# A change to a kernel

A Trainium2 kernel in raw Bass. Each change is traced through the code before it is run; then its result is given, and at the end why.

## The inputs

From the reference program:

~~~python
D_MODEL = 1024
BATCH = 1
SEQ = 2048
DEPTH = 1
DEC_BATCH = 8
DEC_SEQ = 8
PAST_LEN = 4096
PAGE_SIZE = 128
SSM_WIDTH = D_MODEL // 2
SSM_GROUP = 16
N_SSM_GROUPS = SSM_WIDTH // SSM_GROUP
SSM_STATE = 64
ATTN_WIDTH = D_MODEL - SSM_WIDTH
HEAD_DIM = 64
N_HEADS = ATTN_WIDTH // HEAD_DIM
N_KV_HEADS = 2
GQA = N_HEADS // N_KV_HEADS
KV_WIDTH = N_KV_HEADS * HEAD_DIM
IN_WIDTH = SSM_WIDTH + ATTN_WIDTH + 2 * KV_WIDTH
WINDOW = 128
BLOCK = 128
NUM_BUCKETS = 32
MAX_DISTANCE = 128
N_EXPERT_GROUPS = 4
EXPERTS_PER_GROUP = 4
N_EXPERTS = N_EXPERT_GROUPS * EXPERTS_PER_GROUP
TOP_K = 2
D_EXPERT = 256
N_MOD = 6
EPS = 1e-6
NEG_INF = -1e30
kernel_name = "hymba_s5_swa_sink_hmoe_decode_step"
~~~

The reference program's inputs, by name, type and shape:

~~~text
x_prompt: float32 [1, 2048, 1024]
x_sample: float32 [8, 8, 1024]
cache_k: float32 [1, 8, 128, 2, 64]
cache_v: float32 [1, 8, 128, 2, 64]
state_ssm_re: float32 [1, 8, 32, 64]
state_ssm_im: float32 [1, 8, 32, 64]
c_prompt: float32 [1, 1024]
c_sample: float32 [8, 1024]
rel_bias_table: float32 [32, 8]
w_ada: float32 [1, 1024, 6144]
b_ada: float32 [1, 6144]
g_pre_mix: float32 [1, 1024]
g_post_mix: float32 [1, 1024]
g_pre_ffn: float32 [1, 1024]
g_post_ffn: float32 [1, 1024]
w_in: float32 [1, 1024, 1280]
ssm_lam_re: float32 [1, 32, 64]
ssm_lam_im: float32 [1, 32, 64]
ssm_log_dt: float32 [1, 32]
ssm_b_re: float32 [1, 32, 64, 16]
ssm_b_im: float32 [1, 32, 64, 16]
ssm_c_re: float32 [1, 32, 16, 64]
ssm_c_im: float32 [1, 32, 16, 64]
ssm_d: float32 [1, 512]
w_glu: float32 [1, 512, 512]
b_glu: float32 [1, 512]
attn_sinks: float32 [1, 8]
g_ssm_out: float32 [1, 512]
g_attn_out: float32 [1, 512]
w_out: float32 [1, 1024, 1024]
w_group_router: float32 [1, 1024, 4]
b_group_router: float32 [1, 4]
w_expert_router: float32 [1, 1024, 4, 4]
b_expert_router: float32 [1, 4, 4]
w_exp_gate: float32 [1, 16, 1024, 256]
w_exp_up: float32 [1, 16, 1024, 256]
w_exp_down: float32 [1, 16, 256, 1024]
~~~

## The kernel

This version passes the check below. Parts that the changes do not touch are left out, as marked.

~~~python
import math
from contextlib import ExitStack
import numpy as np
import concourse.bass as bass
from concourse import mybir
F32 = mybir.dt.float32
F32R = mybir.dt.float32r
BF16 = mybir.dt.bfloat16
I32 = mybir.dt.int32
U32 = mybir.dt.uint32
ALU = mybir.AluOpType
ACT = mybir.ActivationFunctionType
AX = mybir.AxisListType
P = 128
D = 1024
KD = D // P
# ... lines 17 to 20 left out
NT = NPT + 1
# ... lines 22 to 27 left out
NG, GC, NST = 32, 16, 64
L = 8
NCH = SEQ // L
WIN = 128
NBUCKET = 32
NH, NKV, GQ = 8, 2, 4
NE, EPG, NEG_ = 16, 4, 4
DE = 256
EPS = 1e-6
MASKED = -1e30
class Semaphores:
# ... lines 39 to 42 left out
    def get(self, name):
        self.held.append(self.nc.alloc_semaphore(name=name))
# ... lines 45 to 51 left out
class Stage:
# ... lines 53 to 58 left out
    def sb(self, name, shape, dt=F32):
        return self.stack.enter_context(self.nc.sbuf_tensor(f"{self.tag}_{name}", shape, dt))
    def ps(self, name, shape, dt=F32):
        return self.stack.enter_context(self.nc.psum_tensor(f"{self.tag}_{name}", shape, dt))
    def sem(self, name):
        return self.top.get(f"{self.tag}_{name}")
    def block(self):
        return self.stack.enter_context(self.nc.Block())
class Routing:
    def place(self, nc, area, at):
        self.area, self.at = area, at
        own = lambda name, a, shape: nc.alloc_sbuf_tensor_at(f"route_{name}", shape, F32, offset=at + a * D * 4)
        self.wgu, self.wd, self.o = own("wgu", 0, [P, 12 * D]), own("wd", 12, [P, 6 * D]), own("o", 18, [P, 2, D])
# ... lines 72 to 75 left out
    def constants(self, s):
        self.first_gu = [s.sem(f"first_gu{e}") for e in range(NSL)]
        self.x2_stored, self.hn_stored = s.sem("x2_stored"), s.sem("hn_stored")
        self.rc, self.before = (s.stack.enter_context(s.nc.sbuf_tensor(f"route_{n}", [P, w], F32, side="right")) for n, w in (("rc", RCW), ("before", P)))
# ... lines 80 to 87 left out
        self.eng, self.sem, self.base, self.n = eng, sem, 0, 0
    def then(self, ins):
        ins.then_inc(self.sem, 1)
        self.n += 1
        self.eng.wait_ge(self.sem, self.base + self.n)
    def mark(self, ins):
        ins.then_inc(self.sem, 1)
        self.n += 1
def three_products(nc, out, hi, lo, w_hi, w_lo, first, final):
    nc.tensor.matmul(out, hi, w_hi, start=first, stop=False)
    nc.tensor.matmul(out, hi, w_lo, start=False, stop=False)
    return nc.tensor.matmul(out, lo, w_hi, start=False, stop=final)
def mod_row(T, row, r=0, n=P):
# ... lines 101 to 131 left out
        hi, lo = (hl[:, :, n, :].rearrange("p b (k n) -> p b k n", k=KD) for n in range(2))
# ... lines 133 to 150 left out
        st = s.sb("st", [P, 4, 4])
# ... lines 152 to 175 left out
        stored = [s.sem("st_even"), s.sem("st_odd")]
        squared, meaned, rooted, rstd_ready = (s.sem(n) for n in ("squared", "meaned", "rooted", "rstd"))
        hn_ready, t_done, moved_a, moved_v = s.sem("hn_ready"), s.sem("t_done"), s.sem("moved_a"), s.sem("moved_v")
        mm_done, out_a, out_v = s.sem("mm_done"), s.sem("out_a"), s.sem("out_v")
        reduced, sins, step, pstep, e_ready, singles = (s.sem(n) for n in ("reduced", "sins", "step", "pstep", "e_ready", "singles"))
# ... lines 181 to 356 left out
            def out(t):
                act.wait_ge(rstd_ready, t + 2 if t else 1)
                if t:
                    act.wait_ge(stored[(t + 1) % 2], (t + 1) // 2 * 16)
                for c, (c0, n) in enumerate(cols):
                    act.wait_ge(mm_done, t * 3 + c + 1)
                    A(proj[:, (t + 1) % 2, c0:c0 + n], ps_m[:, c, 0:n], ACT.Copy, scale=st[:, (t + 1 if t else 0) % 4, 3:4]).then_inc(out_a, 1)
# ... lines 364 to 383 left out
            def split(k):
                act.wait_ge(w_in[k], 16)
                A(whi[:, k, :], raw[k], ACT.Copy, scale=gcol[:, k:k + 1]).then_inc(rounded, 1)
# ... lines 387 to 541 left out
            def ts(out, a, s1, s2, o1, o2):
                then(vec.tensor_scalar(out, a, s1, s2, o1, o2))
            def tt(out, a, b, op):
                then(vec.tensor_tensor(out, a, b, op))
# ... lines 546 to 812 left out
    half = NBUCKET // 2
# ... lines 814 to 823 left out
        self.tab, self.wide, self.hot = s.sb("tab", [NBUCKET + 1, NH]), s.sb("wide", [NBUCKET + 1, NH, P]), s.sb("hot", [NBUCKET + 1, BW])
        self.rows, self.banks = s.sb("rows", [P, NH, BW]), banks
        self.loaded, self.masked, self.widened, self.done, self.moved = (s.sem(n) for n in ("tab_loaded", "masked", "widened", "bias_done", "bias_moved"))
# ... lines 827 to 902 left out
def s5(nc, T, top, cT, first, proj_stored):
    with Stage(nc, top, "s5") as s:
# ... lines 905 to 911 left out
        A, B = s.sb("A", [P, 2, NCH + DB]), s.sb("B", [P, 2, NCH])
# ... lines 913 to 922 left out
        states, y_done, yT_ready, y_flipped, y_out = (s.sem(n) for n in ("states", "y_done", "yT_ready", "y_flipped", "y_out"))
        turned, added, g_ready, a_ready, b_ready, h_ready = (s.sem(n) for n in ("turned", "added", "g_ready", "a_ready", "b_ready", "h_ready"))
# ... lines 925 to 997 left out
        def _(act):
            C = nc.scalar.activation
# ... lines 1000 to 1007 left out
            def before(g):
# ... lines 1009 to 1012 left out
            def out(g):
                act.wait_ge(y_done, g + 1)
                if g >= 2:
                    act.wait_ge(y_flipped, g - 1)
                C(yT[:, g % 2, :], ps_v[:, 0:NCH + DB], ACT.Copy).then_inc(yT_ready, 1)
# ... lines 1018 to 1057 left out
                nc.tensor.matmul(ps_v[:, 0:NCH + DB], R(q, "T"), uT[:, q, :], start=True, stop=False)
# ... lines 1059 to 1185 left out
RG = 32
PIECES = 4
class MixingWeights:
    def __init__(self, held, plan):
# ... lines 1190 to 1193 left out
        at = -(-held.nc.sbuf_base // 32) * 32
        area = sb("area", [P, 2 * (2 + KD), D], F32R)
        plan.place(held.nc, area, at)
        self.hi, self.lo = area[:, 0:2 + KD, :], area[:, 2 + KD:, :]
# ... lines 1198 to 1202 left out
    def keep(self, held):
        sb = held.sb
        self.y, self.at, self.z2 = sb("y", [P, 2, SW]), sb("at", [P, 2, AW]), sb("z2", [P, 2, SW])
# ... lines 1206 to 1221 left out
    def split(self, nc, pool, T, first, early):
        first.results.all_stored(pool)
        nc.gpsimd.memset(self.w_rt[:, :, NR:], 0.0).then_inc(self.padded, 1)
        for r in range(3):
            load_sample_mod(pool, T, self.mod[:, 1, r, :], 2 + r, self.smods)
        self.load_raw(pool, T, 0)
        self.load_raw(pool, T, 1)
        early.clear()
        for k in range(2 + KD):
            pool.wait_ge(self.odd if k % 2 else self.even, (k // 2 + 1) * 16)
            nc.gpsimd.tensor_copy(self.hi[:, k, :], self.raw[:, k % 2, :]).then_inc(self.rounded, 1)
            pool.wait_ge(self.rounded, k + 1)
            for n in range(PIECES):
                c = slice(n * D // PIECES, (n + 1) * D // PIECES)
                last = nc.gpsimd.tensor_tensor(self.lo[:, k, c], self.raw[:, k % 2, c], self.hi[:, k, c].bitcast(F32), ALU.subtract)
            last.then_inc(self.rest, 1)
            pool.wait_ge(self.rest, k + 1)
            if k < KD:
                self.load_raw(pool, T, k + 2)
        self.load(pool, T)
        pool.wait_ge(self.smods, 3 * 2 * DB * 16)
        pool.wait_ge(self.rows_in, 10 * 16)
        pool.wait_ge(self.padded, 1)
# ... lines 1245 to 1257 left out
def attention(nc, T, top, mw, first, early, staging):
# ... lines 1259 to 1261 left out
    with Stage(nc, top, "at") as s:
# ... lines 1263 to 1268 left out
        nm, ds = s.sb("nm", [P, 2, NH]), s.sb("ds", [P, 2, NH])
# ... lines 1270 to 1277 left out
        ps_s, ps_q, ps_t, ps_o = s.ps("ps_s", [P, 4, 512]), s.ps("ps_q", [P, 512]), s.ps("ps_t", [P, 2, 512]), s.ps("ps_o", [P, 512])
# ... lines 1279 to 1416 left out
        def _(dve):
# ... lines 1418 to 1425 left out
            def minima(p, half):
# ... lines 1427 to 1437 left out
                else:
                    k0 = WIN * blocks_of(ORDER[p])[0]
                    dve.wait_ge(sunk, 1)
                    for h in HEADS[half]:
                        at = h % 2 * 2 * WIN
# ... lines 1443 to 1464 left out
            def out(p):
                dve.wait_ge(rden, p + 1)
                dve.wait_ge(attended, p + 1)
                if ORDER[p] == "S":
                    for half, bank in enumerate((ps_o, ps_q)):
                        c = slice(half * NKV, (half + 1) * NKV)
                        last = vec.tensor_tensor(s_o[:, c, :, :].rearrange("p k b d -> p k (b d)"), bank[:, :].rearrange("p (k m) -> p k m", k=NKV),
                                                 rd[:, p % 2, c].unsqueeze(2).broadcast_to([P, NKV, 4 * HD]), ALU.mult)
                    last.then_inc(o_out, 1)
                else:
                    t = ORDER[p]
                    if t >= 2:
                        dve.wait_ge(tile_out[t % 2], t // 2 * 16)
                    vec.tensor_tensor(o[:, t % 2, :].rearrange("p (k g d) -> p k g d", k=NKV, g=GQ), ps_o[:, :].rearrange("p (g k d) -> p k g d", g=GQ, k=NKV),
                                      rd[:, p % 2, :].rearrange("p (k g) -> p k g", k=NKV).unsqueeze(3).broadcast_to([P, NKV, GQ, HD]), ALU.mult).then_inc(o_out, 1)
# ... lines 1480 to 1512 left out
        def _(pe):
# ... lines 1514 to 1544 left out
            def scores(p, half):
# ... lines 1546 to 1556 left out
                else:
                    t = ORDER[p]
                    k0 = WIN * blocks_of(t)[0]
                    for g in range(2):
                        for kv in range(NKV):
                            rows, h = slice(kv * HD, (kv + 1) * HD), kv * GQ + 2 * half + g
                            at = g * 2 * WIN
# ... lines 1564 to 1566 left out
            def turn(p, half):
# ... lines 1568 to 1577 left out
                else:
                    for n, h in enumerate(HEADS[half]):
                        for k in blocks_of(ORDER[p]):
                            at = (n % 2 * 2 + k) * P
# ... lines 1582 to 1639 left out
def mixing(nc, T, top, m, lg, plan, ident):
    with Stage(nc, top, "mx") as s:
        w_rt, b_glu, g_s, g_a, mod = m.w_rt, m.b_glu, m.g_s, m.g_a, m.mod
        y, at, x = m.y, m.at, s.sb("x", [P, 2, D])
# ... lines 1644 to 1651 left out
        st = s.sb("st", [P, 2, 12])
        half = s.sb("half", [P, 2])
# ... lines 1654 to 1657 left out
        S = {n: s.sem(n) for n in names}
# ... lines 1659 to 1665 left out
            def sem(self, name):
                return S[f"{name}_{'odd' if self.par else 'even'}"]
        def run(eng, step, pairs=HALF - 1):
# ... lines 1669 to 1682 left out
        def _(sp):
# ... lines 1684 to 1707 left out
            def step(before2, before, tile, after, after2):
# ... lines 1709 to 1743 left out
        def _(pool):
# ... lines 1745 to 1760 left out
            def step(before2, before, tile, after, after2):
# ... lines 1762 to 1769 left out
        def _(act):
# ... lines 1771 to 1798 left out
            def parts(u):
# ... lines 1800 to 1805 left out
            def step(before2, before, tile, after, after2):
# ... lines 1807 to 1844 left out
        def _(dve):
# ... lines 1846 to 1903 left out
            def step(before2, before, tile, after, after2):
# ... lines 1905 to 1946 left out
        def _(pe):
# ... lines 1948 to 1986 left out
            def route(u):
# ... lines 1988 to 1990 left out
                for k in range(KD):
                    at = k % 4 * RG
# ... lines 1993 to 1999 left out
            def step(before2, before, tile, after, after2):
# ... lines 2001 to 2026 left out
            fold(Tile(0, LAST - 1))
            route(Tile(0, LAST))
            fold(Tile(0, LAST))
# ... lines 2030 to 2035 stand in the diff
assert (NE - 3) % NSL == 1 and (NE - 2) % NSL == 2 and (NE - 1) % NSL == 0
LAG = 3
AHEAD = 2
# ... lines 2039 to 2044 stand in the diff
    RC[_n] = (_at, _w)
    _at += _w
# ... lines 2047 to 2058 stand in the diff
    E16 = [P, NT, NE]
    with Stage(nc, top, "ex") as s:
        rc, before = plan_in.rc, plan_in.before
        at_hi = -(-nc.sbuf_base // 32) * 32
        w_hi = s.sb("w_hi", [P, 2, KD * 2 * DE], F32R)
        wd_hi, ident = s.sb("wd_hi", [P, 2, D], F32R), s.sb("ident", [P, P])
        own = lambda name, at, shape, dt=F32: nc.alloc_sbuf_tensor_at(f"ex_{name}", shape, dt, offset=at)
        at = -(-nc.sbuf_base // 32) * 32
        x_lo_odd = s.sb("x_lo_odd", [P, KD, P], F32R)
        before_h, ones_h, A = own("before_h", at, [P, P], BF16), own("ones_h", at + 256, [P, P], BF16), own("A", at + 512, E16, BF16)
# ... lines 2069 to 2073 left out
        sd, st_, sp_ = (s.sb(n, [P, 2 * NT]) for n in ("sd", "stau", "srow"))
        tail = s.sb("tail", [P, NT, 4])
        wts, sf = (tail[:, :, 2 * n:2 * n + 2].rearrange("p t k -> p k t") for n in range(2))
# ... lines 2077 to 2079 left out
        ones16 = s.sb("ones16", [P, NE])
        wgu, wd = plan_in.wgu, plan_in.wd
        x, at_xT = s.sb("x", [P, U, D + 4]), -(-nc.sbuf_base // 32) * 32
        xT = [s.sb(f"xT{n}", [P, KD, P], F32R) for n in range(2)]
        x_lo = [s.sb("x_lo_even", [P, KD, P], F32R), x_lo_odd]
        x_bf = x[:, :, :].rearrange("p n d -> p (n d)").bitcast(BF16)
        Pm = x_bf[:, 0:2 * NT * P].rearrange("p (t n) -> p t n", n=P)
        Tq = x_bf[:, 2 * NT * P:2 * NT * (P + 2 * NTILE)].rearrange("p (t a n) -> p t a n", a=2, n=NTILE)
        at_row5 = -(-nc.sbuf_base // 32) * 32
        wd_lo, a_hi, a_lo = (s.sb(n, [P, 2, k], F32R) for n, k in (("wd_lo", D), ("a_hi", P), ("a_lo", P)))
        at_lo = -(-nc.sbuf_base // 32) * 32
        w_lo = s.sb("w_lo", [P, 2, KD * 2 * DE], F32R)
# ... lines 2092 to 2094 left out
        cmp = gates[0:1, :].rearrange("p (t e) -> p t e", e=NE)
        o, free = plan_in.o, s.sb("free", [16, 4])
        o_all, TE = o[:, :, :].rearrange("p n d -> p (n d)"), NT * NE
        OH, prod = (o_all[:, n * 2 * TE:(n + 1) * 2 * TE].rearrange("p (k t e) -> p k t e", k=2, e=NE) for n in range(2))
        hits = [o_all[:, a:a + NT * NTILE // 2].bitcast(BF16).rearrange("p (t n) -> p t n", n=NTILE) for a in (6 * TE, 2 * TE)]
        sumt, slot = o_all[:, 4 * TE:5 * TE].rearrange("p (e t) -> p e t", t=NT), o_all[:, 5 * TE:6 * TE].rearrange("p (t e) -> p t e", e=NE)
        ps_t, ps_h, ps_a, ps_o = s.ps("ps_t", [P, 2, 512]), s.ps("ps_h", [P, 2, 512]), s.ps("ps_a", [P, 512]), s.ps("ps_o", [P, D])
# ... lines 2102 to 2120 stand in the diff
                S[name, n] = s.sem(f"{name}{n}")
        for e in range(NSL):
            S["first_gu", e], S["first_d", e] = plan_in.first_gu[e], s.sem(f"first_d{e}")
        for n in range(NT):
            S["f", n] = s.sem(f"f{n}")
        for t in range(NKEPT, NT):
            S["x2", t] = s.sem(f"x2_{t}")
        HT = NTILE // 2
# ... lines 2129 to 2133 left out
        sem = lambda name, par: S[f"{name}_{'odd' if par else 'even'}"]
# ... lines 2135 to 2139 left out
        def _(sp):
# ... lines 2141 to 2162 left out
            def gate_up_weights(t, n):
                e, fresh, slot = expert(t)
# ... lines 2165 to 2167 left out
            def down_weights(t, n):
                e, fresh, slot = expert(t)
                sp.wait_ge(S["d_done"], t + 1)
                sp.dma_start(d_slots[:, bass.ds(slot, 1), :, :], dv[:, bass.ds(e, 1), :, :], cond=fresh).then_inc(S["d", n], 16)
            for t in range(U):
                if t + AHEAD >= NSL:
                    gate_up_weights(t + AHEAD, (t + AHEAD) % U)
                if t >= NSL:
                    down_weights(t, t)
                if t == 1:
                    store_row5()
            with sp.Fori(1, NTILE // U - 1) as i:
# ... lines 2180 to 2187 stand in the diff
                for t in tiles:
                    load_x2(t)
            def load_x2_flipped(tile, t):
                sp.wait_ge(S["x_flipped"], tile + 1)
                load_x2(t)
            for n in range(U):
                t = NTILE - U + n
                if t + AHEAD < NTILE:
                    gate_up_weights(t + AHEAD, (n + AHEAD) % U)
                down_weights(t, n)
# ... lines 2198 to 2206 stand in the diff
                R = rows_of(t)
                sp.dma_start(f_of(t)[R, :], T["acc"][t * P:t * P + R.stop, :]).then_inc(S["f", t], 16)
            sp.wait_ge(S["gu_done"], NTILE - 1)
            for t in (0, *range(13, NT)):
                load_x2(t)
            sp.wait_ge(S["d_done"], NSL + NTILE)
            sp.wait_ge(S["out5"], 4 * 16)
            sp.dma_start(G2[:, 0, :], mod_row(T, 5)).then_inc(S["G2_in"], 16)
            sp.wait_ge(S["st_even"], (HT + 1) * 16)
            sp.wait_ge(S["st_odd"], (HT + 1) * 16)
            for t in range(NT):
                load_f(t)
                if t == 8:
                    for b in range(DB):
                        sp.dma_start(G2[b * DT:(b + 1) * DT, 1, :], mod_row(T, 5, 1 + b, DT)).then_inc(S["G2_samples"], 16)
# ... lines 2222 to 2227 stand in the diff
            pool.wait_ge(S["cleared5"], 1)
            for a in range(4):
                q = slice(a * 256, (a + 1) * 256)
                pool.dma_start(bias5[32 * a:32 * a + NRW, :], T["b_ada"][:, 5 * D + a * 256:5 * D + (a + 1) * 256].partition_broadcast(NRW)).then_inc(S["consts5"], 16)
                pool.dma_start(gain5[32 * a:32 * a + NRW, :], T["g_post_ffn"][:, q].partition_broadcast(NRW)).then_inc(S["consts5"], 16)
            pool.wait_ge(plan_in.hn_stored, 16)
            pool.wait_ge(S["tail_out"], 16)
            pool.wait_ge(S["rows_ready"], 1)
            chain = Steps(pool, S["weighed"])
# ... lines 2237 to 2241 left out
                nc.gpsimd.tensor_tensor(wt[:, n:n + 1], wt2[:, 0:1], wt2[:, 1:2], ALU.add).then_inc(S["wt_ready"], 1)
# ... lines 2243 to 2247 left out
                    pool.wait_ge(sem("st", (t - 1) % 2), ((t - 1) // 2 + 2) * 16)
# ... lines 2249 to 2269 left out
                nc.gpsimd.tensor_tensor(f_of(t), f_of(t), x2_of(t), ALU.add).then_inc(S["y_pool"], 1)
        @blk.scalar
        def _(act):
            act.sem_inc(S["o_out_a"], 2)
# ... lines 2274 to 2278 left out
            def move_x(t, par):
                act.wait_ge(S["x_flipped"], t + 1)
                for h in range(2):
                    A(xT[par][:, 4 * h:4 * h + 4, :], ps_t[:, h, :].rearrange("p (k n) -> p k n", k=4), ACT.Copy).then_inc(S["x_moved_a"], 1)
            def round_w(t, par, parts, slot):
                for c in parts:
                    A(w_hi[:, par, c * PW:(c + 1) * PW], wgu[:, bass.ds(slot * (KD * 2 * DE) + c * PW, PW)], ACT.Copy).then_inc(S["w_rounded"], 1)
            def weights_of(t, n, q):
                act.wait_ge(S["gu", n], q * 32 + 32)
                return act.value_load(plan[0:1, 2, bass.ds(t, 1)], min_val=0, max_val=NSL - 1)
# ... lines 2289 to 2301 stand in the diff
                act.wait_ge(S["d_done"], t + NSL + 1)
                act.wait_ge(sem("st", par), q * 16 + 16)
                for c in range(2):
# ... lines 2305 to 2312 stand in the diff
                if n == 0:
                    for t in range(NT):
# ... lines 2315 to 2320 stand in the diff
                act.wait_ge(S["first_gu", e], 32)
            slot = weights_of(1, 1, 0)
            round_w(1, 1, range(PARTS // 2), slot)
            move_x(1, 1)
            round_w(1, 1, range(PARTS // 2, PARTS), slot)
            gate(0, 0)
# ... lines 2327 to 2332 left out
            def step(t, k, i, more=True):
                par = k % 2
                gate(t, par)
                if more:
                    move_x(t + 2, par)
                    slot = weights_of(t + 2, (k + 2) % U, i + (k + 2) // U)
                    round_w(t + 2, par, range(PARTS // 2), slot)
                out(t - 1, 1 - par, i * (U // 2) + (k - 1) // 2)
                move_a(t)
                round_d(t, k % U, i + k // U, slot_of(t))
                if more:
                    round_w(t + 2, par, range(PARTS // 2, PARTS), slot)
            with act.Fori(0, NTILE // U - 1) as i:
                for k in range(1, U + 1):
# ... lines 2347 to 2357 stand in the diff
            act.wait_ge(S["x_moved_v"], 2 * NTILE)
            act.wait_ge(S["G2_in"], 16)
            A(ps_gain, G2[:, 0, :], ACT.Copy).then_inc(S["gain_moved"], 1)
            def root(t):
                R = rows_of(t)
                act.wait_ge(S["f", t], 16)
                A(junk[R, :], f_of(t)[R, :], ACT.Square, accum_out=norm[R, t, 0:1]).then_inc(S["summed"], 1)
# ... lines 2365 to 2380 left out
        def _(dve):
            vec = nc.vector
            dve.sem_inc(S["w_split"], NSL * PARTS)
            chain = Steps(dve, S["step"])
            tt = lambda o, a, b, op: chain.then(vec.tensor_tensor(o, a, b, op))
            ts = lambda o, a, x, y, p, q: chain.then(vec.tensor_scalar(o, a, x, y, p, q))
            red = lambda o, a, op: chain.then(vec.tensor_reduce(o, a, AX.X, op))
            mg, gp, m1, m2, e2, den, top1 = (f17[n][:, :] for n in ("mg", "gp", "m1", "m2", "e2", "den", "top1"))
            ohg, eq, ex, sel, tmp, oh1, oh2 = (f68[n] for n in ("ohg", "eq", "ex", "sel", "tmp", "oh1", "oh2"))
            over4 = lambda a: a.unsqueeze(2).broadcast_to([P, NT, 4])
            wide = [P, NT, NEG_, EPG]
            def first_max(out, vals, m):
                red(m, vals, ALU.max)
                tt(eq[:, :, :], vals, over4(m), ALU.is_equal)
# ... lines 2395 to 2403 stand in the diff
            dve.wait_ge(S["de"], 1)
            each = prod[:, 0, :, :].rearrange("p t (g e) -> p t g e", g=NEG_)
            tt(each, el.rearrange("p t (g e) -> p t g e", g=NEG_), ohg[:, :, :].unsqueeze(3).broadcast_to(wide), ALU.mult)
            red(sel[:, :, :], each.rearrange("p t g e -> p t e g"), ALU.add)
            first_max(oh1, sel[:, :, :], m1)
            chain.then(vec.scalar_tensor_tensor(tmp[:, :, :], oh1[:, :, :], MASKED, sel[:, :, :], ALU.mult, ALU.add))
            first_max(oh2, tmp[:, :, :], m2)
            vec.tensor_tensor(e2, m2, m1, ALU.subtract).then_inc(S["de"], 1)
            dve.wait_ge(S["de"], 2)
            tt(eq[:, :, :], ohg[:, :, :], over4(C["valid"]), ALU.mult)
# ... lines 2414 to 2435 stand in the diff
            tt(sumt[:, :, :], sumt[:, :, :], counts, ALU.subtract)
            tt(sumt[:, :, :], sumt[:, :, :], begin[:, :].unsqueeze(2).broadcast_to([P, NE, NT]), ALU.add)
# ... lines 2438 to 2457 stand in the diff
                    vec.tensor_tensor(w_lo[:, par, c * PW:(c + 1) * PW], wgu[:, bass.ds(slot * (KD * 2 * DE) + c * PW, PW)],
                                      w_hi[:, par, c * PW:(c + 1) * PW].bitcast(F32), ALU.subtract).then_inc(S["w_split"], 1)
            split_w(0, 0, range(1), 0)
            dve.wait_ge(S["turned"], 1)
            chain.then(vec.tensor_copy(rowf[:, :], ps_i[:, NTILE:]))
            chain.then(vec.scalar_tensor_tensor(rowf[:, :], rowf[:, :], float(P), ps_i[:, 0:NTILE], ALU.mult, ALU.add))
            vec.tensor_scalar(rows[:, :], rowf[:, :], -1.0, 0.0, ALU.add, ALU.max).then_inc(S["rows_ready"], 1)
# ... lines 2465 to 2467 left out
            vec.tensor_scalar(to[:, :], none[:, :], -1.0, None, ALU.add).then_inc(S["to_ready"], 1)
# ... lines 2469 to 2477 left out
            chain.then(vec.scalar_tensor_tensor(slot_w, slot_w, -float(NSL), expert, ALU.mult, ALU.add))
            vec.tensor_copy(plan[:, :, :], et[:, :, :]).then_inc(S["planned"], 1)
            dve.wait_ge(S["planned"], 1)
            def move_x(t, par):
                for h in range(2):
                    part = slice(4 * h, 4 * h + 4)
# ... lines 2484 to 2495 stand in the diff
            def gate(t, n):
                par = n % 2
                dve.wait_ge(S["th_ready"], t + 1)
                vec.scalar_tensor_tensor(sg[:, :], th[:, :], 1.0, ps_h[:, par, 0:DE], ALU.add, ALU.mult).then_inc(S["sg_ready"], 1)
                dve.wait_ge(S["sg_ready"], t + 1)
                dve.wait_ge(S["wt_ready"], t + 1)
                vec.scalar_tensor_tensor(a[:, :], sg[:, :], wt[:, n:n + 1], ps_h[:, par, DE:], ALU.mult, ALU.mult).then_inc(S["a_ready"], 1)
# ... lines 2503 to 2506 left out
            split_w(1, 1, range(PARTS // 2, PARTS), slot_of(1))
            dve.wait_ge(S["consts5"], 8 * 16)
            vec.tensor_tensor(bias5, ps_h[:, 1, 0:256], bias5, ALU.add).then_inc(S["mod5"], 1)
            dve.wait_ge(S["mod5"], 1)
            vec.tensor_tensor(bias5, bias5, gain5, ALU.mult).then_inc(S["row5"], 1)
            gate(0, 0)
# ... lines 2513 to 2518 stand in the diff
                own = slot_of(t)
                gate(t, k % U)
                if more:
# ... lines 2522 to 2527 stand in the diff
            with dve.Fori(0, NTILE // U - 1) as i:
                for k in range(1, U + 1):
# ... lines 2530 to 2537 stand in the diff
                vec.reciprocal(norm[R, t, 2:3], norm[R, t, 1:2]).then_inc(S["rstd"], 1)
                dve.wait_ge(S["rstd"], t + 1)
                gain = G2[R, 1, :] if t == LAST else ps_gain
                if t in BY_POOL:
                    vec.scalar_tensor_tensor(f_of(t), f_of(t), norm[R, t, 2:3], gain, ALU.mult, ALU.mult).then_inc(S["gained"], 1)
                    return
                vec.scalar_tensor_tensor(ps_f[R, :], f_of(t)[R, :], norm[R, t, 2:3], gain, ALU.mult, ALU.mult).then_inc(S["g_ready"], 1)
# ... lines 2545 to 2547 left out
                vec.tensor_tensor(f_of(t)[R, :], ps_f[R, :], x2_of(t)[R, :], ALU.add).then_inc(S["y_ready"], 1)
            dve.wait_ge(S["gain_moved"], 1)
            for t in range(NT):
                if t == LAST:
                    dve.wait_ge(S["G2_samples"], DB * 16)
                finish(t)
        @blk.tensor
# ... lines 2555 to 2575 stand in the diff
                    pe.wait_ge(S["x_moved_v"], t * 2)
                for k in range(KD):
                    last = nc.tensor.transpose(ps_t[:, k // 4, k % 4 * P:(k % 4 + 1) * P], x[:, n, k * P:(k + 1) * P], ident[:, :])
                last.then_inc(S["x_flipped"], 1)
            def gate_up(t, n):
                pe.wait_ge(S["x_moved_v"], t * 2 + 2)
                pe.wait_ge(S["w_split"], (t + NSL + 1) * PARTS)
                for k in range(KD):
                    at = slice(k * 2 * DE, (k + 1) * 2 * DE)
                    last = three_products(nc, ps_h[:, n % 2, :], xT[n % 2][:, k, :], x_lo[n % 2][:, k, :], w_hi[:, n % 2, at], w_lo[:, n % 2, at], k == 0, k == KD - 1)
                last.then_inc(S["gu_done"], 1)
            def flip_a(t):
                pe.wait_ge(S["a_ready"], t + 1)
# ... lines 2589 to 2604 stand in the diff
                    if n == U or k == 1:
                        flip_x(t0 + k + 2, (k + 2) % U, i + (k + 2) // U)
                    down(t0 + k - 1)
# ... lines 2608 to 2613 stand in the diff
            flip_a(0)
            pe.wait_ge(S["mod5"], 1)
            with pe.Fori(0, NTILE // U - 1) as i:
# ... lines 2617 to 2626 stand in the diff
    swap[q, (q + NST) % P] = 1
    hsel = np.zeros((NH, NKV, P), np.float32)
    for r in range(P):
        for kv in range(NKV):
            hsel[kv * GQ + r // DT % GQ, kv, r] = 1
    return {"ident": np.eye(P, dtype=np.float32), "swap": swap, "sgn": np.where(q < NST, 1, -1).astype(np.float32)[:, None],
# ... lines 2633 to 2638 left out
        T[name] = nc.dram_tensor(f"scratch_{name}", shape, dt).ap()
# ... lines 2640 to 2672 left out
    arrays, T = {}, {}
# ... lines 2674 to 2676 left out
        T[name] = nc.dram_tensor(f"in_{name}_dram", a.shape, mybir.dt.from_np(a.dtype), kind="ExternalInput").ap()
# ... lines 2678 to 2682 left out
~~~

## The check

Each version is built for the chip and then run in the instruction-level simulator with its race detector on. The run must end, and the outputs must be finite and agree with the reference within bounds. A version can fail by a data race, a semaphore race, a deadlock, NaN or inf, wrong values, a read of memory that it has not written, or a refusal by the build. The simulator fills memory that was never written with NaN and refuses most reads of bytes that still belong to an earlier tile.

## Change 1, to the kernel above

~~~diff
--- before.py
+++ after.py
@@ -2030,6 +2030,7 @@
 PAIRS = 2 * (SEQ + NS)
 NTILE = (PAIRS + NE * (P - 1)) // P
 NSLOT = NTILE * P
+LAST_TILE = NTILE - 1
 NSL = 3
 U = 4
 NKEPT = 0
@@ -2039,6 +2040,7 @@
 PARTS = 4
 PW = KD * 2 * DE // PARTS
 MAGIC_R = 12582912.0
+MIDDLE = (P - 1) / 2
 RC = {}
 _at = 0
 for _n, _w in (("iota", P), ("tile", 2 * NT), ("order", 4), ("keep", NE * NT), ("q", 1), ("valid", NT), ("dump", 2 * NT), ("tau", NTILE), ("place", NTILE), ("nowhere", 1)):
@@ -2047,12 +2049,13 @@
 RCW = _at
 def routing_constants():
     q = np.arange(P)
-    parts = {"iota": np.tile(np.arange(P), (P, 1)), "tile": np.tile(np.arange(NT), (P, 2)), "order": np.tile([8, 4, 2, 1], (P, 1)),
+    parts = {"iota": np.tile(np.arange(P) - MIDDLE, (P, 1)), "tile": np.tile(np.arange(NT), (P, 2)), "order": np.tile([8, 4, 2, 1], (P, 1)),
              "keep": np.tile((np.arange(NT) > 0).astype(int), (P, NE)), "q": q[:, None] + 1, "nowhere": q[:, None] + TOK + 1, "place": np.arange(NTILE) * P + q[:, None], "tau": np.tile(np.arange(NTILE), (P, 1))}
     valid = np.ones((P, NT))
     valid[NS:, NT - 1] = 0
     dump = np.zeros((P, 2, NT))
     dump[NS:, :, NT - 1] = NSLOT
+    dump -= MIDDLE
     parts["valid"], parts["dump"] = valid, dump.reshape(P, -1)
     return np.concatenate([parts[n] for n in RC], 1).astype(np.float32)
 def moe(nc, T, top, lg, plan_in):
@@ -2102,19 +2105,23 @@
         G2 = wd[:, 4 * D:6 * D].rearrange("p (n d) -> p n d", d=D)
         spare_hi, spare_lo = (nc.alloc_sbuf_tensor_at(f"ex_spare{n}", [P, 8, D], F32, offset=at) for n, at in enumerate((at_hi, at_lo)))
         x2_first, row5 = own("x2_first", at_xT, [P, D]), own("row5", at_row5, [P, 768])
-        x2_of = lambda t: x2_first[:, :] if t < 1 else wgu[:, (t + 3) * D:(t + 4) * D] if t < 9 else x[:, t - 9, 0:D] if t < 13 else spare_hi[:, t - 13, :]
+        x2_of = lambda t: x2_first[:, :] if t < 1 else wgu[:, (t + 3) * D:(t + 4) * D] if t < 9 else x[:, t - 9, 0:D] if t < 13 else spare_hi[:, t - 11, :] if t < 15 else spare_lo[:, t - 13, :]
         w5 = lambda k: wd[:, k * D:(k + 1) * D] if k < 6 else w5_rest[:, k - 6, :]
         bias5, gain5, c5 = row5[:, 0:256], row5[:, 256:512], row5[:, 512:768].rearrange("p (k n) -> p k n", k=KD)
+        last_hi, last_lo = (b[:, (NTILE - 2) % 2, 0:2 * D].rearrange("p (k n) -> p k n", k=2) for b in (w_hi, w_lo))
+        turned = xT[1]
+        last_a = turned[:, 0:2, :], turned[:, 2:4, :]
         norm, eps = s.sb("norm", [P, NT, 3]), s.sb("eps", [P, 1])
-        f_of = lambda t: wgu[:, t * D:(t + 1) * D] if t < 4 else spare_hi[:, t, :] if t < 8 else spare_lo[:, t - 8, :] if t < 16 else wd[:, 2 * D:3 * D]
+        f_of = lambda t: wgu[:, t * D:(t + 1) * D] if t < 4 else spare_hi[:, t, :] if t < 8 else spare_hi[:, t - 8, :] if t < 10 else spare_lo[:, t - 10, :] if t < 12 else spare_lo[:, t - 8, :] if t < 16 else wd[:, 2 * D:3 * D]
         ps_gain, ps_f = (a[:, :, :].rearrange("p n d -> p (n d)") for a in (ps_t, ps_h))
         junk = wd[:, 3 * D:4 * D]
-        names = ("G2_in G2_samples eps_set warm tailed hit tiled tiled_late numbered tail_out weighed wt_ready to_ready summed rooted rstd gained gain_moved y_pool g_ready y_ready y_out cleared5 consts5 w5_in mm5 mod5 row5 out5 ident_in step de exped hot counted planned matched turned rows_ready x_flipped x_moved_a x_moved_v w_rounded w_split d_rounded d_split a_split gu_done th_ready "
-                 "sg_ready a_ready a_flipped a_moved d_done o_out_a st_even st_odd").split()
+        names = ("plain G2_in G2_samples eps_set warm tailed hit tiled tiled_late numbered tail_out weighed wt_ready to_ready summed rooted rstd gained gain_moved y_pool g_ready y_ready y_out cleared5 consts5 w5_in mm5 mod5 row5 out5 ident_in step de exped hot counted planned matched turned rows_ready x_flipped x_moved_a x_moved_v w_rounded w_split d_rounded d_split a_split gu_done th_ready "
+                 "sg_ready a_ready a_flipped a_moved d_first d_done o_out_a st_even st_odd").split()
         S = {n: s.sem(n) for n in names}
         ps_r, ps_c, ps_i = ps_o[:, 0:NT * NE], ps_o[:, 512:512 + NT * NE], ps_a[:, 0:2 * NTILE]
         C = {n: rc[:, a:a + w] for n, (a, w) in RC.items()}
         half = lambda n: slice(0, NT) if n == 0 else slice(NT, 2 * NT)
+        QUARTERS = [slice(a, b) for a, b in ((0, 9), (9, NT), (NT, 26), (26, 2 * NT))]
         blk = s.block()
         for n in range(U):
             for name in ("gu", "d", "x"):
@@ -2180,8 +2187,12 @@
                 for n in range(U):
                     gate_up_weights(i * U + n + AHEAD, (n + AHEAD) % U)
                     down_weights(i * U + n, n)
+            under_way = []
             def load_x2(t):
                 R = rows_of(t)
+                if len(under_way) >= 2:
+                    sp.wait_ge(S["x2", under_way[-2]], 16)
+                under_way.append(t)
                 sp.dma_start(x2_of(t)[R, :], T["x2"][t * P:t * P + R.stop, :]).then_inc(S["x2", t], 16)
             def load_x2_past(tile, tiles):
                 sp.wait_ge(S["w_split"], (tile + NSL + 1) * PARTS)
@@ -2198,9 +2209,8 @@
                 if n == 1:
                     load_x2_past(NTILE - 3, range(1, 5))
                     load_x2_flipped(NTILE - 4, 9)
-                if n == 2:
-                    load_x2_past(NTILE - 2, range(5, 9))
-                    load_x2_flipped(NTILE - 3, 10)
+            load_x2_past(NTILE - 2, range(5, 9))
+            load_x2_flipped(NTILE - 3, 10)
             load_x2_flipped(NTILE - 2, 11)
             load_x2_flipped(NTILE - 1, 12)
             def load_f(t):
@@ -2222,6 +2232,10 @@
             sp.wait_ge(S["y_out"], NT * 16)
         @blk.gpsimd
         def _(pool):
+            nc.gpsimd.memset(ones_h[:, :], 1.0).then_inc(S["plain"], 1)
+            nc.gpsimd.tensor_copy(before_h[:, :], before[:, :]).then_inc(S["plain"], 1)
+            nc.gpsimd.memset(ones16[:, :], 1.0).then_inc(S["plain"], 1)
+            nc.gpsimd.memset(eps[:, :], EPS).then_inc(S["eps_set"], 1)
             pool.dma_start(free[0:16, 0:2], T["rconst"][0:16, 0:2]).then_inc(S["st_even"], 16)
             pool.dma_start(free[0:16, 2:4], T["rconst"][0:16, 2:4]).then_inc(S["st_odd"], 16)
             nc.gpsimd.memset(row5[:, 0:512], 0.0).then_inc(S["cleared5"], 1)
@@ -2289,13 +2303,13 @@
             def gate(t, par):
                 act.wait_ge(S["gu_done"], t + 1)
                 A(th[:, :], ps_h[:, par, 0:DE], ACT.Tanh, scale=0.5).then_inc(S["th_ready"], 1)
-            def move_a(t):
+            def move_a(t, a_hi=a_hi):
                 act.wait_ge(S["a_flipped"], t + 1)
                 A(a_hi[:, :, :], ps_a[:, 0:2 * P].rearrange("p (k n) -> p k n", k=2), ACT.Copy, scale=0.5).then_inc(S["a_moved"], 1)
-            def round_d(t, n, q, slot):
+            def round_d(t, n, q, slot, hi=wd_hi):
                 act.wait_ge(S["d", n], q * 16 + 16)
                 for k in range(2):
-                    A(wd_hi[:, k, :], wd[:, bass.ds(slot * (2 * D) + k * D, D)], ACT.Copy).then_inc(S["d_rounded"], 1)
+                    A(hi[:, k, :], wd[:, bass.ds(slot * (2 * D) + k * D, D)], ACT.Copy).then_inc(S["d_rounded"], 1)
             def slot_of(t):
                 return act.value_load(plan[0:1, 2, bass.ds(t, 1)], min_val=0, max_val=NSL - 1)
             def out(t, par, q):
@@ -2305,8 +2319,6 @@
                     A(o[:, par, c * 512:(c + 1) * 512], ps_o[:, c * 512:(c + 1) * 512], ACT.Copy).then_inc(S["o_out_a"], 1)
             act.wait_ge(S["first_gu", 0], 32)
             round_w(0, 0, range(PARTS), 0)
-            act.wait_ge(S["tailed"], 1)
-            act.dma_start(T["hn2"].rearrange("(n p) d -> p n d", p=P)[:, :, D:], tail[:, :, :]).then_inc(S["tail_out"], 16)
             act.wait_ge(plan_in.x2_stored, 16)
             for n in range(2):
                 act.wait_ge(S["hit"], n + 1)
@@ -2315,6 +2327,9 @@
                         last = A(Tq[:, t, 1, :], hits[0][:, t, :], ACT.Copy, scale=float(t))
                     last.then_inc(S["tiled"], 1)
                 A(Tq[:, half(n), 0, :], hits[n], ACT.Copy, scale=C["q"]).then_inc(S["numbered"], 1)
+                if n == 0:
+                    act.wait_ge(S["tailed"], 1)
+                    act.dma_start(T["hn2"].rearrange("(n p) d -> p n d", p=P)[:, :, D:], tail[:, :, :]).then_inc(S["tail_out"], 16)
             move_x(0, 0)
             act.wait_ge(S["planned"], 1)
             for e in range(1, NSL):
@@ -2347,11 +2362,14 @@
                     step(i * U + k, k, i)
             for k in range(1, U - 1):
                 step(NTILE - U + k, k, NTILE // U - 1, k == 1)
-            gate(NTILE - 1, 1)
+            round_d(LAST_TILE, U - 1, NTILE // U - 1, slot_of(LAST_TILE), last_hi)
+            gate(LAST_TILE, 1)
+            move_a(LAST_TILE, last_a[0])
             out(NTILE - 2, 0, HT - 1)
-            move_a(NTILE - 1)
-            round_d(NTILE - 1, U - 1, NTILE // U - 1, slot_of(NTILE - 1))
-            out(NTILE - 1, 1, HT - 1)
+            act.wait_ge(sem("st", 1), (HT - 1) * 16 + 16)
+            for c, done in enumerate(((S["d_first"], 1), (S["d_done"], LAST_TILE + NSL + 1))):
+                act.wait_ge(*done)
+                A(o[:, 1, c * 512:(c + 1) * 512], ps_o[:, c * 512:(c + 1) * 512], ACT.Copy).then_inc(S["o_out_a"], 1)
             act.wait_ge(S["eps_set"], 1)
             A(norm[:, 0, 1:2], eps[:, :], ACT.Sqrt).then_inc(S["warm"], 1)
             act.wait_ge(S["warm"], 1)
@@ -2395,9 +2413,6 @@
                 tt(eq[:, :, :], eq[:, :, :], C["order"].unsqueeze(1).broadcast_to([P, NT, 4]), ALU.mult)
                 red(top1, eq[:, :, :], ALU.max)
                 tt(out[:, :, :], eq[:, :, :], over4(top1), ALU.is_equal)
-            vec.memset(eps[:, :], EPS).then_inc(S["eps_set"], 1)
-            chain.mark(vec.memset(ones16[:, :], 1.0))
-            chain.then(vec.memset(ones_h[:, :], 1.0))
             gl, el = lg[:, :, 0:NEG_], lg[:, :, NEG_:]
             first_max(ohg, gl, mg)
             vec.tensor_tensor(ex[:, :, :], gl, over4(mg), ALU.subtract).then_inc(S["de"], 1)
@@ -2414,22 +2429,18 @@
             for k, oh in enumerate((oh1, oh2)):
                 chain.mark(vec.tensor_tensor(OH[:, k, :, :].rearrange("p t (g e) -> p t g e", g=NEG_), eq[:, :, :].unsqueeze(3).broadcast_to(wide),
                                              oh[:, :, :].unsqueeze(2).broadcast_to(wide), ALU.mult))
-            chain.then(vec.tensor_copy(before_h[:, :], before[:, :]))
+            dve.wait_ge(S["step"], chain.n)
             vec.tensor_tensor(A[:, :, :], OH[:, 0, :, :], OH[:, 1, :, :], ALU.add).then_inc(S["hot"], 1)
             dve.wait_ge(S["exped"], 2)
             red(gp, ex[:, :, :], ALU.add)
-            chain.then(vec.reciprocal(gp, gp))
-            ts(den, e2, 1.0, None, ALU.add, ALU.bypass)
-            chain.then(vec.reciprocal(den, den))
-            tt(wts[:, 0, :], gp, den, ALU.mult)
-            tt(wts[:, 1, :], wts[:, 0, :], e2, ALU.mult)
+            chain.mark(vec.tensor_scalar(den, e2, 1.0, None, ALU.add, ALU.bypass))
             dve.wait_ge(S["counted"], 1)
-            counts = prod[:, 1, :, :].rearrange("p t e -> p (t e)").rearrange("p (e t) -> p e t", e=NE)
-            chain.then(vec.tensor_copy(counts, ps_c.rearrange("p (t e) -> p e t", t=NT)))
-            chain.then(vec.tensor_tensor_scan(sumt[:, :, :].rearrange("p e t -> p (e t)"), C["keep"], counts.rearrange("p e t -> p (e t)"), 0.0, ALU.mult, ALU.add))
+            counts = ps_c.rearrange("p (e t) -> p e t", e=NE)
+            chain.then(vec.tensor_tensor_scan(sumt[:, :, :].rearrange("p e t -> p (e t)"), C["keep"], ps_c, 0.0, ALU.mult, ALU.add))
             ts(nt[:, :], sumt[:, :, NT - 1], 1.0 / P, (P - 1.0) / P - 0.5 + 0.5 / P, ALU.mult, ALU.add)
             ts(nt[:, :], nt[:, :], MAGIC_R, None, ALU.add, ALU.bypass)
             ts(nt[:, :], nt[:, :], -MAGIC_R, 1.0, ALU.add, ALU.max)
+            dve.wait_ge(S["plain"], 3)
             chain.then(vec.tensor_tensor_scan(end[:, :], ones16[:, :], nt[:, :], 0.0, ALU.mult, ALU.add))
             tt(begin[:, :], end[:, :], nt[:, :], ALU.subtract)
             ts(begin[:, :], begin[:, :], float(P), None, ALU.mult, ALU.bypass)
@@ -2438,20 +2449,25 @@
             tt(slot[:, :, :], sumt[:, :, :].rearrange("p e t -> p t e"), ps_r.rearrange("p (t e) -> p t e", t=NT), ALU.add)
             tt(prod[:, :, :, :], OH[:, :, :, :], slot[:, :, :].unsqueeze(1).broadcast_to([P, 2, NT, NE]), ALU.mult)
             red(sf, prod[:, :, :, :], ALU.add)
-            dve.sem_inc(S["tailed"], 1)
             tt(sd[:, :].rearrange("p (k t) -> p k t", k=2), sf, C["dump"].rearrange("p (k t) -> p k t", k=2), ALU.add)
-            ts(st_[:, :], sd[:, :], 1.0 / P, 0.5 / P - 0.5, ALU.mult, ALU.add)
-            ts(st_[:, :], st_[:, :], MAGIC_R, None, ALU.add, ALU.bypass)
+            ts(st_[:, :], sd[:, :], 1.0 / P, MAGIC_R, ALU.mult, ALU.add)
             ts(st_[:, :], st_[:, :], -MAGIC_R, None, ALU.add, ALU.bypass)
             chain.then(vec.scalar_tensor_tensor(sp_[:, :], st_[:, :], -float(P), sd[:, :], ALU.mult, ALU.add))
-            wide_t, wide_p = [P, NT, NTILE], [P, NT, P]
+            wide_t = [P, NT, NTILE]
             for n in range(2):
                 vec.tensor_tensor(hits[n], st_[:, half(n)].unsqueeze(2).broadcast_to(wide_t), C["tau"].unsqueeze(1).broadcast_to(wide_t), ALU.is_equal).then_inc(S["hit"], 1)
+                if n == 0:
+                    chain.mark(vec.reciprocal(gp, gp))
+                    chain.mark(vec.reciprocal(den, den))
+            dve.wait_ge(S["step"], chain.n)
+            tt(wts[:, 0, :], gp, den, ALU.mult)
+            vec.tensor_tensor(wts[:, 1, :], wts[:, 0, :], e2, ALU.mult).then_inc(S["tailed"], 1)
             dve.wait_ge(plan_in.x2_stored, 16)
             dve.wait_ge(S["hit"], 2)
             vec.tensor_tensor(Tq[:, half(1), 1, :], hits[1], C["tile"][:, half(1)].unsqueeze(2).broadcast_to(wide_t), ALU.mult).then_inc(S["tiled_late"], 1)
-            for n in range(2):
-                vec.tensor_tensor(Pm[:, half(n), :], sp_[:, half(n)].unsqueeze(2).broadcast_to(wide_p), C["iota"].unsqueeze(1).broadcast_to(wide_p), ALU.is_equal).then_inc(S["matched"], 1)
+            for at in QUARTERS:
+                wide_p = [P, at.stop - at.start, P]
+                vec.tensor_tensor(Pm[:, at, :], sp_[:, at].unsqueeze(2).broadcast_to(wide_p), C["iota"].unsqueeze(1).broadcast_to(wide_p), ALU.is_equal).then_inc(S["matched"], 1)
             def split_w(t, par, parts, slot):
                 for c in parts:
                     dve.wait_ge(S["w_rounded"], t * PARTS + c + 1)
@@ -2484,12 +2500,13 @@
                     dve.wait_ge(S["x_moved_a"], t * 2 + h + 1)
                     vec.tensor_tensor(x_lo[par][:, part, :], ps_t[:, h, :].rearrange("p (k n) -> p k n", k=4), xT[par][:, part, :].bitcast(F32),
                                       ALU.subtract).then_inc(S["x_moved_v"], 1)
-            def split_d(t, slot):
+            def split_a(t, a_hi=a_hi, a_lo=a_lo):
                 dve.wait_ge(S["a_moved"], t + 1)
                 vec.scalar_tensor_tensor(a_lo[:, :, :], ps_a[:, 0:2 * P].rearrange("p (k n) -> p k n", k=2), 0.5, a_hi[:, :, :].bitcast(F32), ALU.mult, ALU.subtract).then_inc(S["a_split"], 1)
+            def split_d(t, slot, hi=wd_hi, lo=wd_lo):
                 for k in range(2):
                     dve.wait_ge(S["d_rounded"], t * 2 + k + 1)
-                    vec.tensor_tensor(wd_lo[:, k, :], wd[:, bass.ds(slot * (2 * D) + k * D, D)], wd_hi[:, k, :].bitcast(F32), ALU.subtract).then_inc(S["d_split"], 1)
+                    vec.tensor_tensor(lo[:, k, :], wd[:, bass.ds(slot * (2 * D) + k * D, D)], hi[:, k, :].bitcast(F32), ALU.subtract).then_inc(S["d_split"], 1)
             def slot_of(t):
                 return dve.value_load(plan[0:1, 2, bass.ds(t, 1)], min_val=0, max_val=NSL - 1)
             split_w(0, 0, range(1, PARTS), 0)
@@ -2513,6 +2530,7 @@
             move_x(2, 0)
             split_w(2, 0, range(PARTS), slot_of(2))
             dve.wait_ge(S["out5"], 4 * 16)
+            split_a(0)
             split_d(0, slot_of(0))
             def step(t, k, i, more=True):
                 par = k % 2
@@ -2522,6 +2540,7 @@
                     move_x(t + 2, par)
                     slot = slot_of(t + 2)
                     split_w(t + 2, par, range(PARTS // 2), slot)
+                split_a(t)
                 split_d(t, own)
                 if more:
                     split_w(t + 2, par, range(PARTS // 2, PARTS), slot)
@@ -2530,8 +2549,9 @@
                     step(i * U + k, k, i)
             for k in range(1, U - 1):
                 step(NTILE - U + k, k, NTILE // U - 1, k == 1)
-            gate(NTILE - 1, U - 1)
-            split_d(NTILE - 1, slot_of(NTILE - 1))
+            split_d(LAST_TILE, slot_of(LAST_TILE), last_hi, last_lo)
+            gate(LAST_TILE, U - 1)
+            split_a(LAST_TILE, *last_a)
             def finish(t):
                 R = rows_of(t)
                 dve.wait_ge(S["rooted"], t + 1)
@@ -2555,21 +2575,24 @@
         def _(pe):
             pe.sem_inc(S["d_done"], NSL)
             pe.wait_ge(S["hot"], 1)
+            pe.wait_ge(S["plain"], 2)
             a16 = A[:, :, :].rearrange("p t e -> p (t e)")
             nc.tensor.matmul(ps_r, before_h[:, :], a16, start=True, stop=True)
-            nc.tensor.matmul(ps_c, ones_h[:, :], a16, start=True, stop=True).then_inc(S["counted"], 1)
-            for n in range(2):
-                pe.wait_ge(S["matched"], n + 1)
-                pe.wait_ge(S["tiled_late" if n else "tiled"], 1)
-                pe.wait_ge(S["numbered"], n + 1)
-                for i in range(half(n).start, half(n).stop):
+            nc.tensor.matmul(ps_c.rearrange("p (e t) -> p e t", e=NE), ones_h[:, :], A[:, :, :].rearrange("p t e -> p e t"), start=True, stop=True).then_inc(S["counted"], 1)
+            for q, at in enumerate(QUARTERS):
+                pe.wait_ge(S["matched"], q + 1)
+                pe.wait_ge(S["tiled_late" if q >= 2 else "tiled"], 1)
+                pe.wait_ge(S["numbered"], q // 2 + 1)
+                for i in range(at.start, at.stop):
                     last = nc.tensor.matmul(ps_i, Pm[:, i, :], Tq[:, i, :, :].rearrange("p a n -> p (a n)"), start=(i == 0), stop=(i == 2 * NT - 1))
             last.then_inc(S["turned"], 1)
             pe.wait_ge(S["w5_in"], 3 * 16)
-            for k in range(KD):
-                for j in range(4):
-                    last = nc.tensor.matmul(ps_h[32 * j:32 * j + 32, 1, 0:256], c5[:, k, :], w5(k)[:, j * 256:(j + 1) * 256], start=(k == 0), stop=(k == KD - 1))
-            last.then_inc(S["mm5"], 1)
+            def row_product(ks):
+                for k in ks:
+                    for j in range(4):
+                        last = nc.tensor.matmul(ps_h[32 * j:32 * j + 32, 1, 0:256], c5[:, k, :], w5(k)[:, j * 256:(j + 1) * 256], start=(k == 0), stop=(k == KD - 1))
+                return last
+            row_product(range(KD - 2))
             def flip_x(t, n, q, first=False):
                 pe.wait_ge(S["x", n], q * 16 + 16)
                 if not first:
@@ -2589,16 +2612,20 @@
                 for k in range(2):
                     last = nc.tensor.transpose(ps_a[:, k * P:(k + 1) * P], a[:, k * P:(k + 1) * P], ident[:, :])
                 last.then_inc(S["a_flipped"], 1)
-            def down(t):
+            def down_half(t, c, hi=wd_hi, lo=wd_lo, a_hi=a_hi, a_lo=a_lo):
+                at = slice(c * 512, (c + 1) * 512)
+                pe.wait_ge(S["o_out_a"], t * 2 + c + 1)
+                for k in range(2):
+                    last = three_products(nc, ps_o[:, at], a_hi[:, k, :], a_lo[:, k, :], hi[:, k, at], lo[:, k, at], k == 0, k == 1)
+                return last
+            def ready(t):
                 pe.wait_ge(S["a_moved"], t + 1)
                 pe.wait_ge(S["a_split"], t + 1)
                 pe.wait_ge(S["d_split"], t * 2 + 2)
-                for c in range(2):
-                    at = slice(c * 512, (c + 1) * 512)
-                    pe.wait_ge(S["o_out_a"], t * 2 + c + 1)
-                    for k in range(2):
-                        last = three_products(nc, ps_o[:, at], a_hi[:, k, :], a_lo[:, k, :], wd_hi[:, k, at], wd_lo[:, k, at], k == 0, k == 1)
-                last.then_inc(S["d_done"], 1)
+            def down(t):
+                ready(t)
+                down_half(t, 0)
+                down_half(t, 1).then_inc(S["d_done"], 1)
             def steps(t0, i, n):
                 for k in range(1, n + 1):
                     gate_up(t0 + k, k % U)
@@ -2608,6 +2635,7 @@
                     flip_a(t0 + k)
             pe.wait_ge(S["ident_in"], 16)
             flip_x(0, 0, 0, True)
+            row_product(range(KD - 2, KD)).then_inc(S["mm5"], 1)
             flip_x(1, 1, 0)
             gate_up(0, 0)
             flip_x(2, 2, 0)
@@ -2617,10 +2645,14 @@
                 steps(i * U, i, U)
             last_i = NTILE // U - 1
             steps(NTILE - U, last_i, U - 2)
-            gate_up(NTILE - 1, U - 1)
-            down(NTILE - 2)
-            flip_a(NTILE - 1)
-            down(NTILE - 1)
+            gate_up(LAST_TILE, U - 1)
+            ready(NTILE - 2)
+            down_half(NTILE - 2, 0)
+            flip_a(LAST_TILE)
+            down_half(NTILE - 2, 1).then_inc(S["d_done"], 1)
+            ready(LAST_TILE)
+            down_half(LAST_TILE, 0, last_hi, last_lo, *last_a).then_inc(S["d_first"], 1)
+            down_half(LAST_TILE, 1, last_hi, last_lo, *last_a).then_inc(S["d_done"], 1)
 def constants():
     q = np.arange(P)
     swap = np.zeros((P, P), np.float32)
~~~

### Trace

**Step 1. The diff in order.**
- Constants: `LAST_TILE`, `MIDDLE` = 63.5; `iota` and `dump` shifted by -63.5.
- Overlays: `x2_of` 13..16 and `f_of` 8..11 move; `last_hi`/`last_lo` are views of `w_hi`/`w_lo`, `last_a` of `xT[1]`. New semaphores `plain`, `d_first`; new `QUARTERS`.
- SP: at most two x2 loads in flight; loads 5..8 and 10 move after the last `down_weights`.
- Pool: fills `ones_h`, `before_h`, `ones16`, `eps`.
- ACT: tail store moves; the last tile is reordered.
- DVE: counts stay in PSUM, weights are computed later, `Pm` is built in quarters, `split_a` leaves `split_d`.
- PE: `plain` wait, transposed count product, `row_product` in two parts, `down` in halves at the end.

**Step 2. Is the centred rounding right?** NT = 17, NTILE = (4224 + 2032)//128 = 48, NSLOT = 6144. For slot 128t + p, `sd` is 128t + p - 63.5. Divided by 128 this is t plus at most 0.496 either way. Adding 12582912, where fp32 spacing is 1, rounds to t, also at slot 0 (-0.496 gives 0). `sp_` is then p - 63.5, exactly the shifted `iota`. A padding row has `sf` 0 and `sd` 6080.5, giving tile 48, which matches no `tau` in 0..47. The old bias 0.5/P - 0.5 equals -63.5/128, so the values agree.

**Step 3. Pool as the new writer.** PE waits `plain` 2, DVE waits 3, ACT waits `eps_set` 1. The Trainium skill's GPSIMD page says Pool instructions are no barrier between cores. However, each core finishes its share of one before the next, and completion joins all eight, so the second completion implies the first. No Pool instruction reads another's output here. `ones_h` and `before_h` lie under `x_lo_odd`; DVE writes that only in `move_x(1, 1)`, far behind its `counted` wait, which follows PE's `plain` wait. The `before` array has no load wait in any printed line of this stage, nor does `rc`, so the load's ordering lies earlier; that line is left out.

**Step 4. Counts read from PSUM.** `ps_c` becomes expert-major: output [P,16,17] and moving operand `p e t` agree. The scan takes `keep` from SBUF and `ps_c` from PSUM; the later subtraction also has one PSUM input. That keeps the one-PSUM-input rule stated in the Trainium skill's PSUM page. `ps_r` is in bank 0 of `ps_o`, `ps_c` in bank 1. The next PE write there is `down(0)`, which needs `a_split` and `d_split` from DVE much later.

**Step 5. Removed chain waits.** `OH` marks are now covered by `dve.wait_ge(S["step"], chain.n)` before `A` is formed. `den` is marked and covered by the next `then`. The two reciprocals come after `hits[0]`, with a `step` wait before `wts[:, 0]`. `wts[:, 1]` carries `tailed`, and `sf` was completed by `red` earlier, so the tail store reads finished bytes. Could ACT waiting on `tailed` between its halves stop DVE? DVE reaches `tailed` after only its own work, so there is no cycle. `hits[1]` lies on `prod`, last read by `red(sf, ...)`, which was waited for.

**Step 6. Quarters.** Slices 0-9, 9-17, 17-26, 26-34 cover the 34 planes. For q = 0,1 PE waits `tiled` and `numbered` 1; for q = 2,3 `tiled_late` and `numbered` 2; `matched` runs 1..4. `start` occurs at i = 0 only.

**Step 7. The row product.** k = 0..5, then `flip_x(0)` into `ps_t`, then k = 6,7. The open groups sit in bank 1 of `ps_h`, one per quadrant, untouched by the transposes. `ident_in` aside, `flip_x(0)` needs only the gather, which follows `rows_ready`; PE issued `turned` before, so no cycle. Is anything under `c5` or `w5_rest` overwritten after `x_flipped` but before `mm5`? `c5` lies in the first 3072 bytes of `wd_lo`, written only after DVE's `out5` wait. The address of `w5_rest` is left out; if it were under `xT[0]`, `x_lo_even` or half 1 of `w_hi`/`w_lo`, the old order would have protected it and the new one might not. This remains open, without a printed line showing a clash.

**Step 8. Last tile's weight buffers.** (48 - 2) % 2 = 0, so `last_hi` is half 0 of `w_hi`, 2048 of 4096 columns. ACT's `step(46)` contains `gate(46)`, which waits `gu_done` 47, so `gate_up(46)`, the last reader of half 0, has finished. DVE writes `last_lo` after `d_rounded` 95 and 96, hence also after that. `xT[1]` is read last by `gate_up(47)`; `move_a(47)` follows `gate(47)` and its `gu_done` 48; `split_a` follows `a_moved` 48. The operands are F32R like the old ones, [P,2,128] and [P,2,1024].

**Step 9. Order and liveness at the end.** `round_d(47)` waits for the load that SP issues at `d_done` 48, that is 3 preset plus `down(0..44)`; ACT has already passed `out(45)`. PE's `flip_a` itself waits only `a_ready`, so can it overwrite `ps_a` still being read? `ready(46)` before it waits `a_moved` 47 and `a_split` 47. `down_half(46, 0)` needs `o_out_a` 93; `out(45)` brought it to 94, which also serves half 1. ACT runs `move_a(47)` before `out(46)`; `move_a` needs `flip_a(47)`, which needs DVE `gate(47)`, which needs ACT's earlier `gate`. No cycle. `down_half(47, 0)` needs 95, given by `out(46)` column half 0; ACT then reads bank 1 while PE writes bank 0. `d_first` lets ACT read bank 0 while PE writes bank 1. Final `d_done` is 51, the awaited value.

**Step 10. Tail overlays.** x2 13,14 take `spare_hi` 2,3 and 15,16 `spare_lo` 2,3: half 0 beyond `last_hi`/`last_lo`, free at `gu_done` 47. `f_of` uses `spare_hi` 4-7, 0, 1 and `spare_lo` 0, 1, 4-7, disjoint from those. Pieces 0 and 1 are loaded after `d_done` 51 and both store semaphores, so `down(47)` has read them. x2_0 covers `xT[0]` only (4096 bytes), not `last_a`.

**Step 11. SP throttle.** Loads run 1-4, 9, 5-8, 10, 11, 12, 0, 13-16, each on its own semaphore. Tile 3 waits x2_1, 9 waits x2_3, 5 waits x2_4: all issued earlier. They delay `down_weights(46)` only by a DMA. The moved 5..8 load still waits for `w_split` of tile 46.

**Step 12. Forecast.** No fault follows from the printed lines. The riskiest new access is the last tile's writing into `w_hi` half 0 and `xT[1]`, closed by `act.wait_ge(S["gu_done"], t + 1)` in `gate`. The remaining doubt is the unseen place of `w5_rest`, which would be a data race. The expected outcome is a pass.

Verdict before the run: it passes the check (chance of passing: 77 in 100).

### Result

The version passed the check.

## Why change 1 passed

A near version failed with a data race:

~~~text
RaceCondition: Single-core race (core 0)
WRITE(ex_a_hi) without proper synchronization with prior op READ(ex_a_hi) which is PE instruction #6334, but this WRITE is only synchronized with PE instructions through #6332.
Prior Instruction I-13525 :  PE Matmult out=[dt.float32@ex_ps_o_set+512:[[1024, 128], [1, 512]]] in=[dt.float32r@ex_wd_lo_set+512:[[2048, 128], [1, 512]], dt.float32r@ex_a_hi_set:[[256, 128], [1, 128]]] start_tensor_calc=False stop_tensor_calc=False tile_size=(128, 128) tile_position=(0, 0) 
[cut]
~~~

From that version to this one:

~~~diff
--- before.py
+++ after.py
@@ -2110,4 +2110,6 @@
         bias5, gain5, c5 = row5[:, 0:256], row5[:, 256:512], row5[:, 512:768].rearrange("p (k n) -> p k n", k=KD)
         last_hi, last_lo = (b[:, (NTILE - 2) % 2, 0:2 * D].rearrange("p (k n) -> p k n", k=2) for b in (w_hi, w_lo))
+        turned = xT[1]
+        last_a = turned[:, 0:2, :], turned[:, 2:4, :]
         norm, eps = s.sb("norm", [P, NT, 3]), s.sb("eps", [P, 1])
         f_of = lambda t: wgu[:, t * D:(t + 1) * D] if t < 4 else spare_hi[:, t, :] if t < 8 else spare_hi[:, t - 8, :] if t < 10 else spare_lo[:, t - 10, :] if t < 12 else spare_lo[:, t - 8, :] if t < 16 else wd[:, 2 * D:3 * D]
@@ -2302,5 +2304,5 @@
                 act.wait_ge(S["gu_done"], t + 1)
                 A(th[:, :], ps_h[:, par, 0:DE], ACT.Tanh, scale=0.5).then_inc(S["th_ready"], 1)
-            def move_a(t):
+            def move_a(t, a_hi=a_hi):
                 act.wait_ge(S["a_flipped"], t + 1)
                 A(a_hi[:, :, :], ps_a[:, 0:2 * P].rearrange("p (k n) -> p k n", k=2), ACT.Copy, scale=0.5).then_inc(S["a_moved"], 1)
@@ -2363,5 +2365,5 @@
             round_d(LAST_TILE, U - 1, NTILE // U - 1, slot_of(LAST_TILE), last_hi)
             gate(LAST_TILE, 1)
-            move_a(LAST_TILE)
+            move_a(LAST_TILE, last_a[0])
             out(NTILE - 2, 0, HT - 1)
             act.wait_ge(sem("st", 1), (HT - 1) * 16 + 16)
@@ -2499,5 +2501,5 @@
                     vec.tensor_tensor(x_lo[par][:, part, :], ps_t[:, h, :].rearrange("p (k n) -> p k n", k=4), xT[par][:, part, :].bitcast(F32),
                                       ALU.subtract).then_inc(S["x_moved_v"], 1)
-            def split_a(t):
+            def split_a(t, a_hi=a_hi, a_lo=a_lo):
                 dve.wait_ge(S["a_moved"], t + 1)
                 vec.scalar_tensor_tensor(a_lo[:, :, :], ps_a[:, 0:2 * P].rearrange("p (k n) -> p k n", k=2), 0.5, a_hi[:, :, :].bitcast(F32), ALU.mult, ALU.subtract).then_inc(S["a_split"], 1)
@@ -2550,5 +2552,5 @@
             split_d(LAST_TILE, slot_of(LAST_TILE), last_hi, last_lo)
             gate(LAST_TILE, U - 1)
-            split_a(LAST_TILE)
+            split_a(LAST_TILE, *last_a)
             def finish(t):
                 R = rows_of(t)
@@ -2611,5 +2613,5 @@
                     last = nc.tensor.transpose(ps_a[:, k * P:(k + 1) * P], a[:, k * P:(k + 1) * P], ident[:, :])
                 last.then_inc(S["a_flipped"], 1)
-            def down_half(t, c, hi=wd_hi, lo=wd_lo):
+            def down_half(t, c, hi=wd_hi, lo=wd_lo, a_hi=a_hi, a_lo=a_lo):
                 at = slice(c * 512, (c + 1) * 512)
                 pe.wait_ge(S["o_out_a"], t * 2 + c + 1)
@@ -2650,6 +2652,6 @@
             down_half(NTILE - 2, 1).then_inc(S["d_done"], 1)
             ready(LAST_TILE)
-            down_half(LAST_TILE, 0, last_hi, last_lo).then_inc(S["d_first"], 1)
-            down_half(LAST_TILE, 1, last_hi, last_lo).then_inc(S["d_done"], 1)
+            down_half(LAST_TILE, 0, last_hi, last_lo, *last_a).then_inc(S["d_first"], 1)
+            down_half(LAST_TILE, 1, last_hi, last_lo, *last_a).then_inc(S["d_done"], 1)
 def constants():
     q = np.arange(P)
~~~

The riskiest new order is on PE: `flip_a(LAST_TILE)` now stands between `down_half(NTILE - 2, 0)` and `down_half(NTILE - 2, 1)`. ACT's `move_a` waits only for `a_flipped`, which `flip_a` raises, so half 1 of tile 46 may still be reading `a_hi`.

The near version still wrote `a_hi` there. Its message fits: the write is ordered with PE through #6332, likely the last transpose of `flip_a(47)`. The unordered reader #6334 writes `ex_ps_o_set+512` from `ex_wd_lo_set+512` and `ex_a_hi_set`, which is the second product of `down_half(46, 1)`. The writer is likely `move_a(47)`; the printed part of the message does not name its engine.

Before the change `down(NTILE - 2)` stood whole before `flip_a(NTILE - 1)`, so the same wait covered every reader.

Here `last_a = turned[:, 0:2, :], turned[:, 2:4, :]` sends the last tile's `a_hi` and `a_lo` to `xT[1]`. Its last reader is `gate_up(47)`, since 3 % 2 = 1. ACT's `gate(LAST_TILE, 1)` waits `gu_done` 48 before `move_a`, and `split_a` follows `a_moved` 48. The rule, two accesses to the same bytes by two engines, at least one of them a write, without proper synchronization between them, comes from the message and the code. The passing run is a simulator run; a chip run is not run.

The trace in hindsight. The forecast was right. Step 8 decided it, with the `gu_done` 48 wait that frees `xT[1]`; it did not say that keeping `a_hi` would have raced with `down_half(46, 1)`.

Step 3, "DVE writes that only in `move_x(1, 1)`", is false: every later `move_x` with `par` 1, such as tile 3, also writes `x_lo[1]`; the first write is what matters. Step 5, "DVE reaches `tailed` after only its own work", is false: DVE first waits `exped` 2, `counted` 1 and `plain` 3, from other engines; none of the printed waits depends on ACT's later `tailed` wait. Step 11, "They delay `down_weights(46)` only by a DMA", undercounts: the throttle waits of loads 3, 4 and 9, on `x2_1`, `x2_2` and `x2_3`, all stand before it; the outcome is unchanged, since those loads were issued earlier.

Steps 3 and 7 left the loading of `before` and the place of `w5_rest` to left-out lines; the pass reports no race there in the simulator.

To carry over. When a producer's step is moved between two halves of its predecessor's consumer, check that the wait freeing each single operand buffer covers the second half too, or that the new step writes other bytes whose last reader is waited for.
